# A change to a kernel

A Trainium2 kernel in Tile. Each change is traced through the code before it is run; then its result is given, and at the end why.

## The inputs

From the reference program:

~~~python
D_MODEL = 1024
BATCH = 1
SEQ = 256
DEPTH = 2
DEC_BATCH = 8
DEC_SEQ = 1
PAST_LEN = 1024
PAGE_SIZE = 128
F32 = jnp.float32
RET_HEADS = 4
RET_DK = 128
RET_DV = 128
RET_CHUNK = 128
ROPE_BASE = 10000.0
SSD_HEADS = 16
SSD_HEAD_DIM = 64
SSD_GROUPS = 2
SSD_STATE = 128
SSD_CONV = 4
SSD_CHUNK = 128
SSD_INNER = SSD_HEADS * SSD_HEAD_DIM
SSD_CONV_DIM = SSD_INNER + 2 * SSD_GROUPS * SSD_STATE
SWA_Q_HEADS = 8
SWA_KV_HEADS = 2
SWA_HEAD_DIM = 64
WINDOW = 128
SWA_QBLK = 128
N_BUCKETS = 32
BUCKET_MAX_DIST = 128
D_FF = ((8 * D_MODEL // 3 + 255) // 256) * 256
ALPHA = (2 * DEPTH) ** 0.25
BETA = (8 * DEPTH) ** -0.25
EPS = 1e-5
IN_SIZES = (RET_HEADS * RET_DK, RET_HEADS * RET_DK, RET_HEADS * RET_DV, RET_HEADS * RET_DV,
            SSD_INNER, SSD_CONV_DIM, SSD_HEADS,
            SWA_Q_HEADS * SWA_HEAD_DIM, SWA_KV_HEADS * SWA_HEAD_DIM, SWA_KV_HEADS * SWA_HEAD_DIM,
            3 * D_MODEL)
N_IN = sum(IN_SIZES)
~~~

The reference program's inputs, by name, type and shape:

~~~text
x_prompt: float32 [1, 256, 1024]
x_sample: float32 [8, 1, 1024]
state_ret: float32 [2, 8, 4, 128, 128]
state_ssm: float32 [2, 8, 16, 64, 128]
state_conv: float32 [2, 8, 3, 1536]
cache_swa_k: float32 [2, 8, 128, 2, 64]
cache_swa_v: float32 [2, 8, 128, 2, 64]
w_in: float32 [2, 1024, 8464]
conv_w: float32 [2, 4, 1536]
conv_b: float32 [2, 1536]
dt_bias: float32 [2, 16]
a_log: float32 [2, 16]
d_skip: float32 [2, 16]
ssd_norm_w: float32 [2, 1024]
sinks: float32 [2, 8]
rel_bias: float32 [32, 8]
w_br_ret: float32 [2, 512, 1024]
w_br_ssd: float32 [2, 1024, 1024]
w_br_swa: float32 [2, 512, 1024]
w_out: float32 [2, 1024, 1024]
ln1_g: float32 [2, 1024]
ln1_b: float32 [2, 1024]
ln2_g: float32 [2, 1024]
ln2_b: float32 [2, 1024]
w_ffn_gate: float32 [2, 1024, 2816]
w_ffn_up: float32 [2, 1024, 2816]
w_ffn_down: float32 [2, 2816, 1024]
~~~

## The kernel

This version passes the check below. Parts that the changes do not touch are left out, as marked.

~~~python
import math
from contextlib import ExitStack, nullcontext
import numpy as np
import concourse.bass as bass
import concourse.tile as tile
from concourse import mybir
from concourse._compat import with_exitstack
F32 = mybir.dt.float32
F32R = mybir.dt.float32r
AF = mybir.ActivationFunctionType
ALU = mybir.AluOpType
AX = mybir.AxisListType
PSUM = bass.MemoryType.PSUM
DRAM = bass.MemoryType.DRAM
D = 1024
DEPTH = 2
SEQ = 256
NS = 8
T = SEQ + NS
KB = D // 128
N_IN = 8464
D_FF = 2816
KF = D_FF // 128
ALPHA = (2 * DEPTH) ** 0.25
EPS = 1e-5
PAST = 1024
NEG = -1e30
RSCALE = 128**-0.5
WARM = 32
CONV = 1536
QR, KR, VR, GR, ZZ, XBC, DT, QC, KC, GATE = 0, 512, 1024, 1536, 2048, 3072, 4608, 4624, 5136, 5392
def _bucket(dist):
    n, mx = 32, 128
    e = n // 2
    df = np.maximum(dist, 1).astype(np.float32)
    large = e + (np.log(df / np.float32(e)) / np.float32(math.log(mx / e)) * np.float32(n - e)).astype(np.int32)
    return np.where(dist < e, dist, np.minimum(large, n - 1))
def _constants():
    secs = {}
    p = np.arange(128)
    secs["ident"] = np.eye(128)
    secs["ones"] = np.ones((128, 128))
    half = 64
    inv = (10000.0 ** (-np.arange(half) / half)).astype(np.float32)
    pos = np.concatenate([np.arange(SEQ), np.full(NS, PAST)]).astype(np.float32)
    ang = (pos[None, :] * inv[:, None]).astype(np.float32).astype(np.float64)
    cos, sin = np.cos(ang), np.sin(ang)
    cosf = np.concatenate([cos, cos], 0)
    sinf = np.concatenate([-sin, sin], 0)
    secs["cos"], secs["sin"] = cosf, sinf
    i = np.arange(256)
    c0 = (i[None, :] >= p[:, None]).astype(np.float64)
    secs["mask"] = np.concatenate([c0, c0[:, :128]], 1)
# ... lines 54 to 83 left out
    for k, v in secs.items():
        off[k] = (at, v.shape[1])
        at += v.shape[1]
        cols.append(v)
    return np.ascontiguousarray(np.concatenate(cols, 1).astype(np.float32)), off
_CST, _OFF = _constants()
LOG_GAMMA = [math.log(1.0 - 2.0 ** (-5.0 - h)) for h in range(4)]
class Kern:
    def __init__(self, ctx, tc, a):
        self.ctx, self.tc, self.nc, self.a = ctx, tc, tc.nc, a
        self.last, self.after, self.credit = {}, (), 0
        E = ctx.enter_context
        self.cp = E(tc.tile_pool(name="cp", bufs=1))
        self.xp = E(tc.tile_pool(name="xp", bufs=1))
        self.wp = E(tc.tile_pool(name="wp", bufs=4))
        self.wps, self.nstrip = [self.wp], 0
        self.hp = E(tc.tile_pool(name="hp", bufs=3))
        self.hps, self.nsplit = [self.hp], 0
        self.gp = E(tc.tile_pool(name="gp", bufs=4))
        self.psg = E(tc.tile_pool(name="psg", bufs=4, space=PSUM))
        self.psm = E(tc.tile_pool(name="psm", bufs=4, space=PSUM))
        self.dp = E(tc.tile_pool(name="dp", bufs=2, space=DRAM))
    def mm(self, out, lhsT, rhs, start=True, stop=True):
        return self.nc.tensor.matmul(out, lhsT, rhs, start=start, stop=stop).ins
    def tr(self, out, in_):
        k = in_.shape[0]
        self.nc.tensor.transpose(out, in_, self.c("ident")[:k, :k])
    def c(self, name):
        at, n = _OFF[name]
        return self.cst[:, at : at + n]
    def act(self, out, in_, func=AF.Copy, bias=None, scale=1.0, accum=None):
        kw = {}
        if bias is not None:
            kw["bias"] = bias
        if accum is not None:
            kw["accum_out"] = accum
        i = self.nc.scalar.activation(out=out, in_=in_, func=func, scale=scale, **kw)
        self.last[func] = i.ins
        return i.ins
    def tt(self, out, a, b, op):
        return self.nc.vector.tensor_tensor(out=out, in0=a, in1=b, op=op).ins
    def mul(self, out, a, b):
        self.tt(out, a, b, ALU.mult)
    def add(self, out, a, b):
        self.tt(out, a, b, ALU.add)
    def sub(self, out, a, b):
        self.tt(out, a, b, ALU.subtract)
    def stt(self, out, a, s, b, op0, op1):
        return self.nc.vector.scalar_tensor_tensor(out=out, in0=a, scalar=s, in1=b, op0=op0, op1=op1).ins
    def ts(self, out, a, s1, op0, s2=None, op1=None):
        kw = {"op1": op1} if op1 is not None else {}
        self.nc.vector.tensor_scalar(out=out, in0=a, scalar1=s1, scalar2=s2, op0=op0, **kw)
    def dma(self, out, in_):
        return self.nc.gpsimd.dma_start(out, in_).ins
    def ld(self, out, in_):
        return self.nc.gpsimd.dma_start(out, in_).ins
    def pm(self, name):
        return self.psm.tile([128, 512], F32, tag="m", name=name)
    def pg(self, name):
        return self.psg.tile([128, 512], F32, tag="g", name=name)
    def strip(self, pieces, shape, name):
        pool = self.wps[self.nstrip % len(self.wps)]
        self.nstrip += 1
        t = pool.tile([128, 2048], F32, tag="w", bufs=4 if pool is self.wp else 2, name=name)
        v = t[:, : int(np.prod(shape))]
        if len(shape) == 2:
            v = v.rearrange("p (k c) -> p k c", k=shape[0])
        else:
            v = v.rearrange("p (k g c) -> p k g c", k=shape[0], g=shape[1])
        for lo, hi, ap in pieces:
            if len(shape) == 2:
                self.nc.sync.dma_start(v[lo:hi], ap)
            else:
                for g in range(shape[1]):
                    self.nc.sync.dma_start(v[lo:hi, :, g], ap[:, :, g])
        return v
    def wsplit(self, raw, shape, into=None):
        n = int(np.prod(shape))
        if into is None:
            pool = self.hps[self.nsplit % len(self.hps)]
            self.nsplit += 1
            into = tuple(pool.tile([128, 1024], F32R, tag=t, bufs=3 if pool is self.hp else 1, name=t) for t in ("wh", "wl"))
        h, l = into
        spec = {2: "p (a b) -> p a b", 3: "p (a b c) -> p a b c"}[len(shape)]
        kw = dict(zip("abc", shape))
        kw.pop("abc"[len(shape) - 1])
        hv, lv = h[:, :n].rearrange(spec, **kw), l[:, :n].rearrange(spec, **kw)
        hf = h[:, :n].bitcast(F32).rearrange(spec, **kw)
        with self.tc.high_priority(200):
            self.act(hv, raw)
            self.sub(lv, raw, hf)
        if len(shape) == 3:
            hv = h[:, :n].rearrange("p (a b) -> p a b", a=shape[0])
            lv = l[:, :n].rearrange("p (a b) -> p a b", a=shape[0])
        return hv, lv
    def wsplits(self, raws, shape):
        n = int(np.prod(shape))
        t = [self.hp.tile([128, 1024], F32R, tag=t, bufs=3, name=t) for t in ("wh", "wl")]
        return [self.wsplit(r, shape, tuple(x[:, i * n : (i + 1) * n] for x in t)) for i, r in enumerate(raws)]
    def mm3(self, ps, wh, wl, xh, xl, first, last):
        self.mm(ps, wh, xh, first, False)
        self.mm(ps, wh, xl, False, False)
        self.mm(ps, wl, xh, False, last)
    def xsplit(self, h, l, src):
        self.act(h, src)
        self.sub(l, src, h.bitcast(F32))
    def gemm(self, w, x, ps, first=True, last=True):
        wh, wl = w
        n = len(x)
        for k in range(n):
            self.mm3(ps, wh[:, k], wl[:, k], x[k][0], x[k][1], first and k == 0, last and k == n - 1)
    def load_x(self):
        nc, a, cp = self.nc, self.a, self.cp
        keep = _OFF["onehot"][0]
        self.cst = cp.tile([128, keep], F32, name="cst")
        nc.sync.dma_start(self.cst[:, 0:256], a["cst"][:, 0:256])
        self.xb = [self.xp.tile([128, KB, T + 2], F32R, name=f"x{c}") for c in "hl"]
        self.xw = [tuple(t[:, k] for t in self.xb) for k in range(KB)]
        self.x = [(h[:, :T], lo[:, :T]) for h, lo in self.xw]
        xt = [self.T4("xt")[:, :D] for _ in range(2)]
        xs = self.T4("xts")[:NS, :D]
        nc.sync.dma_start(xt[0], a["x_prompt"][0, 0:128])
        nc.sync.dma_start(xt[1], a["x_prompt"][0, 128:256])
        nc.sync.dma_start(xs, a["x_sample"][:, 0])
        self.neg = cp.tile([128, 128], F32R, name="neg")
        nc.vector.memset(self.neg.bitcast(F32), -1.0 / 128)
        self.par = [None] * DEPTH
        ps = self.pg("ps_warm")
        for _ in range(WARM):
            self.mm(ps[:, :128], self.neg, self.neg)
        bias = self.bias_table()
        next(bias)
        self.queue.append(bias)
        for k in range(KB):
            ps = self.pm("ps_x")
            for c in range(2):
                self.tr(ps[:, c * 128 : (c + 1) * 128], xt[c][:, k * 128 : (k + 1) * 128])
            self.tr(ps[:, SEQ:T], xs[:, k * 128 : (k + 1) * 128])
            with self.tc.high_priority(400):
                self.xsplit(*self.x[k], ps[:, :T])
        self.pump(1)
        self.eps = cp.tile([128, 2], F32, name="eps")
        self.alpha = [cp.tile([128, 128], F32R, name=f"al{c}") for c in "hl"]
        h, lo = self.alpha
        self.act(h, self.c("ident"), scale=ALPHA)
        self.stt(lo, self.c("ident"), ALPHA, h.bitcast(F32), ALU.mult, ALU.subtract)
        nc.vector.memset(self.eps[:, 0:1], EPS)
        nc.vector.memset(self.eps[:, 1:2], 4.0 * EPS)
    def load_const(self):
        nc, a = self.nc, self.a
        keep = _OFF["onehot"][0]
        nc.sync.dma_start(self.cst[:, 256:], a["cst"][:, 256:keep])
    def params(self, l):
        nc, a, cp = self.nc, self.a, self.cp
        slot = self.T2("par_rows")
        rows = slot[:100, :128]
        q = self.ld
        q(rows[0:48], a["conv_w"][l].rearrange("t (b c) -> (t b) c", c=128))
        q(rows[48:60], a["conv_b"][l].rearrange("(b c) -> b c", c=128))
        for n, nm in enumerate(("ln1_g", "ln1_b", "ln2_g", "ln2_b", "ssd_norm_w")):
            q(rows[60 + 8 * n : 68 + 8 * n], a[nm][l].rearrange("(b c) -> b c", c=128))
        ps = self.pm("ps_par")
        self.tr(ps[:, :100], rows)
        t = cp.tile([128, 100], F32, name=f"par{l}")
        self.act(t[:, :60], ps[:, :60], scale=0.5)
        self.act(t[:, 60:], ps[:, 60:100])
        row = slot[:1, 128:184]
        for nm, o, n in (("dt_bias", 0, 16), ("a_log", 16, 16), ("d_skip", 32, 16), ("sinks", 48, 8)):
            q(row[:, o : o + n], a[nm][l : l + 1])
        ph = self.pm("ps_head")
        self.mm(ph[:, 0:56], self.c("ones")[0:1], row)
        hd = cp.tile([128, 16 + 16 + 8 + 8], F32, name=f"head{l}")
        self.act(hd[:, 0:16], ph[:, 0:16])
        self.act(hd[:, 16:32], ph[:, 16:32], AF.Exp)
        for s in range(2):
            P = slice(s * 64, s * 64 + 64)
            self.act(hd[P, 32:40], ph[P, 32 + s : 48 : 2])
        self.act(hd[:, 40:48], ph[:, 48:56])
        self.par[l] = (t, hd)
    def bias_table(self):
        nc, a = self.nc, self.a
        keep = _OFF["onehot"][0]
        cs0 = self.T2("cs0")[:, : _CST.shape[1] - keep]
        self.ld(cs0, a["cst"][:, keep:])
        oh, sel = cs0[:32, 0:129], cs0[:8, 129:257]
        rb = self.S([32, 8], "rb")
        self.ld(rb, a["rel_bias"])
        row = self.T2("brow")[:8, :385]
        nc.gpsimd.memset(row[:, :383], NEG)
        self.ld(row[:, 383:385], a["sinks"].rearrange("l h -> h l"))
        yield
        ps = self.pm("ps_rb")
        self.mm(ps[:8, :129], rb, oh)
        nc.vector.tensor_copy(out=row[:, 127:256], in_=ps[:8, :129])
        self.bias_s = self.cp.tile([128, 131], F32, name="bias_s")
        ps = self.pm("ps_bs")
        self.mm(ps[:, :129], sel, row[:, 127:256])
        self.mm(ps[:, 129:131], sel, row[:, 383:385])
        self.act(self.bias_s, ps[:, :131])
        once = self.dp.tile([8, 383], F32, name="bias_row")
        self.ld(once, row[:, :383])
        self.bias = self.dp.tile([8, 128, 383], F32, name="bias")
        for h in range(0, 8, 4):
            self.ld(self.bias[h : h + 4], once[h : h + 4].unsqueeze(1).to_broadcast([4, 128, 383]))
        yield
    def ln_start(self, l, which):
        self.lnp = self.par[l][0], 60 + 16 * which
        par, g0 = self.lnp
        gb = par[:, g0 : g0 + 16].rearrange("p (b k) -> p k b", b=2)
        h, lo = (t[:, :, T : T + 2] for t in self.xb)
        self.nc.vector.tensor_copy(out=h, in_=gb)
        self.sub(lo, gb, h.bitcast(F32))
        with self.tc.issue_after(self.last[AF.Tanh]):
            self.act(self.rs[:, 0:1], self.eps[:, 0:1], AF.Sqrt)
    def residual(self, m, ps, sums, final=False):
        z, (h, lo) = self.z, self.x[m]
        par, g0 = self.lnp
        if final and m == KB - 1:
            self.pstat = self.pg("ps_sum"), self.pm("ps_var")
            self.by_token(self.pstat[1], sums, stop=False)
            sq = self.gp.tile([128, T], F32, tag="t", name="sq")
            self.act(z[m], ps)
            self.act(sq, z[m], AF.Square)
            self.add(self.s1, self.s1, z[m])
            self.by_token(self.pstat[0], self.s1)
            self.by_token(self.pstat[1], sq, start=False)
            self.act(z[m], z[m], AF.Copy, scale=par[:, g0 + m : g0 + m + 1])
            return
        self.stt(z[m], h.bitcast(F32), ALPHA, ps, ALU.mult, ALU.add)
        self.stt(z[m], lo.bitcast(F32), ALPHA, z[m], ALU.mult, ALU.add)
        if m == 0:
            self.z0 = self.gp.tile([128, T], F32R, tag="z0", bufs=1, name="z0")
# ... lines 316 to 319 left out
            if final:
                self.s1 = self.gp.tile([128, T], F32, tag="s1", bufs=1, name="s1")
                self.act(self.s1, z[0])
        elif m == 1:
            if not final:
                self.s1 = self.gp.tile([128, T], F32, tag="s1", bufs=1, name="s1")
            self.add(self.s1, self.s1 if final else z[0], z[1])
        else:
            self.add(self.s1, self.s1, z[m])
        if sums is not None:
            sq = sums if m == 0 else self.gp.tile([128, T], F32, tag="t", name="sq")
# ... lines 331 to 333 left out
        else:
            if m == 0:
                self.pvar = self.pm("ps_var")
            sq = self.gp.tile([128, T], F32, tag="t", name="sq")
            self.act(sq, z[m], AF.Square)
            self.mm(self.pvar[:, :T], self.c("ones"), sq, m == 0, m == KB - 1)
        g = par[:, g0 + m : g0 + m + 1]
        if final:
            self.act(z[m], z[m], AF.Copy, scale=g)
        else:
            self.act(h, z[m], AF.Copy, scale=g)
            self.stt(lo, z[m], g, h.bitcast(F32), ALU.mult, ALU.subtract)
    def shift(self, ps, first=False):
        self.mm(ps, self.neg, self.z0, first, True)
    def ln_stats(self, sums=None):
        gp = self.gp
# ... lines 350 to 352 left out
        ps = self.pm("ps_mu")
        self.mu_mm = self.mm(ps[:, :T], self.c("ones"), self.s1)
        nmu = self.nmu = gp.tile([128, T], F32, tag="s1", bufs=1, name="nmu")
        r = self.rstd = gp.tile([128, T], F32, tag="z0", bufs=1, name="rstd")
        v = self.pvar[:, :T]
        self.act(r, ps[:, :T], AF.Square, scale=1.0 / D)
        self.act(nmu, ps[:, :T], scale=-1.0 / D)
        self.stt(v, v, 1.0 / D, r, ALU.mult, ALU.subtract)
        self.rsqrt(r, v, 1.0, 0)
        with self.tc.issue_after(self.last[AF.Sqrt]):
            self.act(self.rs[:, 0:1], self.eps[:, 0:1], AF.Tanh)
    def ln_finish(self):
        par, g0 = self.lnp
        for k0 in range(0, KB, 2):
            zb = self.zt[:, k0 * T : (k0 + 2) * T].rearrange("p (k t) -> p k t", k=2)
            self.add(zb, zb, self.nmu.unsqueeze(1).to_broadcast([128, 2, T]))
            split = k0 in (6,)
            if split:
                self.mul(zb, zb, self.rstd.unsqueeze(1).to_broadcast([128, 2, T]))
            for k in (k0, k0 + 1):
                z, (h, lo) = self.z[k], self.x[k]
                g, b = (par[:, o + k : o + k + 1] for o in (g0, g0 + 8))
                if split:
                    self.act(h, z, AF.Identity, bias=b, scale=g)
                    i = self.act(z, z, AF.Identity, bias=b, scale=g)
                else:
                    self.stt(z, z, g, self.rstd, ALU.mult, ALU.mult)
                    i = self.act(h, z, AF.Identity, bias=b)
                    j = self.stt(lo, z, b, h.bitcast(F32), ALU.add, ALU.subtract)
            if split:
                h, lo = (t[:, k0 : k0 + 2, :T] for t in self.xb)
                j = self.tt(lo, zb, h.bitcast(F32), ALU.subtract)
        self.normed = i, j
    def unnormed(self, w, after=True):
        ps = self.pg("ps_z")
        with self.tc.issue_after(self.mu_mm) if after else nullcontext():
            self.gemm(w, self.xw, ps[:, : T + 2])
        wc = self.gp.tile([128, 2], F32, tag="wc", bufs=4, name="wc")
        v = self.gp.tile([128, T], F32, tag="t", name="v")
        with self.tc.high_priority(200):
            self.act(wc, ps[:, T : T + 2])
            self.stt(v, self.nmu, wc[:, 0:1], ps[:, :T], ALU.mult, ALU.add)
            self.mul(v, v, self.rstd)
            self.act(v, v, AF.Identity, bias=wc[:, 1:2])
        return v
    def rsqrt(self, out, v, scale, eps):
        self.act(out, v, AF.Sqrt, bias=self.eps[:, eps : eps + 1], scale=scale)
        self.nc.vector.reciprocal(out=out, in_=out)
    def pump(self, n):
        self.credit = self.credit % 1 + n
        while self.credit >= 1 and self.queue:
            g = self.queue[0]
            try:
                with ExitStack() as es:
                    for i in self.after:
                        es.enter_context(self.tc.issue_after(i))
                    pri = {'ssd_decay': -100, 'ssd': -50, 'ret': 100, 'updates': -100}.get(g.__name__)
                    if pri:
                        es.enter_context(self.tc.high_priority(pri))
                    next(g)
            except StopIteration:
                self.queue.pop(0)
            self.credit -= 1
    def drain(self, g):
        while g in self.queue:
            self.pump(1)
    def layer(self, l):
        a, tc = self.a, self.tc
        self.rs = self.gp.tile([128, 8], F32, tag="rs", bufs=1, name="rs")
        self.queue = []
        with ExitStack() as es:
            self.mx = es.enter_context(tc.tile_pool(name=f"mx_{l}", bufs=1, reuse_waits="tile"))
            self.st = self.mx
            self.mixers(l)
        with ExitStack() as es:
            self.fp = es.enter_context(tc.tile_pool(name=f"fp_{l}", bufs=1, reuse_waits="tile"))
# ... lines 429 to 432 left out
    def slot(self, tag, cols, bufs, name, dt=F32):
        return self.mx.tile([128, cols], dt, tag=tag, bufs=bufs, name=name)
    def E8(self, name):
        return self.xp.tile([128, 8 * T], F32, tag="e8", bufs=2, name=name)
    def E4(self, name):
        return self.slot("e4", 4 * T, 3, name)
    def E2(self, name):
        return self.slot("e2", 2 * T, 1, name)
    def E1(self, name):
        return self.slot("e1", T, 4, name)
    def T8(self, name, dt=F32):
        return self.slot("t8", 8 * T, 3, name, dt)
    def T4(self, name):
        return self.slot("t4", 4 * T, 3, name)
    def T2(self, name):
        return self.slot("t2", 2 * T, 6, name)
    def T1(self, name):
        return self.slot("t1", T, 4, name)
    def ST(self, name):
        return self.slot("stg", 512, 2, name)
    def SI(self, name):
        return self.st.tile([128, 4 * T], F32, tag="in", bufs=2, name=name)
    def SO(self, name):
        return self.st.tile([128, 4 * T], F32, tag="out", bufs=2, name=name)
    def S(self, shape, name, tag=None):
        return self.mx.tile(shape, F32, tag=tag or name, bufs=1, name=name)
    def win(self, l, c0, n):
        return self.a["w_in"][l][:, c0 : c0 + n].rearrange("(k p) c -> p k c", p=128)
    def mixers(self, l):
        nc, a = self.nc, self.a
        ucol = lambda raw, u: raw[:, :, u * 128 : (u + 1) * 128]
        self.L = l
        def unit(raw, u):
            w = self.wsplit(ucol(raw, u), (8, 128))
            ps = self.pg("ps_u")
            self.gemm(w, self.x, ps[:, :T])
            return ps
        def halves(c0, n, name, pieces, shape):
            pss = [self.pg("ps_u") for _ in range(n)]
            for i in range(2):
                raw = self.strip([(0, 128, self.win(l, c0, n * 128)[:, 4 * i : 4 * i + 4])], (4, n * 128), name)
                for u in range(0, n, 2):
                    ws = self.wsplits([pieces(raw, u + v) for v in range(2)], shape)
                    if n == 2:
                        for k in range(4):
                            for v in range(2):
                                x = self.x[4 * i + k]
                                self.mm3(pss[v][:, :T], *(w[:, k] for w in ws[v]), *x, i + k == 0, i == 1 and k == 3)
                        continue
                    for v in range(2):
                        self.gemm(ws[v], self.x[4 * i : 4 * i + 4], pss[u + v][:, :T], i == 0, i == 1)
            return pss
        def units(c0, n, name, done, unnormed=False):
            for i in range(0, n, 2):
                raw = self.strip([(0, 128, self.win(l, c0 + i * 128, 256))], (8, 256), name)
                if unnormed:
                    for u in range(2):
                        done(i + u, self.unnormed(self.wsplit(ucol(raw, u), (8, 128)), u > 0))
                    continue
                for u in range(2):
                    ps = unit(raw, u)
                    with self.tc.high_priority(300):
                        done(i + u, ps)
                    self.pump(self.rate)
        self.rate = 1
        if l == 0:
            self.load_x()
# ... lines 500 to 504 left out
        if l == 0:
            for u, ps in enumerate(halves(KC, 2, "w_kv", ucol, (4, 128))):
                put_kv(u, ps)
            head = lambda raw, t: raw.rearrange("p k (g t d) -> p k g t d", g=2, t=4)[:, :, :, t]
            pss = halves(QC, 4, "w_qc", head, (4, 2, 64))
            self.params(0)
            for t, ps in enumerate(pss):
                put_qc(t, ps)
                self.pump(1)
        else:
            units(KC, 2, "w_kv", put_kv, True)
        for i in range(2 if l else 0):
            raw = self.strip(
                [(0, 128, wq[:, :, :, i * 128 : (i + 1) * 128])],
                (8, 2, 128),
                "w_qc",
            )
            for u in range(2):
                put_qc(2 * i + u, self.unnormed(self.wsplit(raw[:, :, :, u * 64 : (u + 1) * 64], (8, 2, 64))))
                self.pump(1)
        swa = self.swa(l)
        self.queue.append(swa)
        rd = self.S([128, 8, 16], "w_dt", "lgs")
        self.ld(rd, self.win(l, DT, 16))
        self.conv_prep(l)
        if l == 0:
# ... lines 531 to 535 left out
        if l > 0:
            with self.tc.high_priority(100):
                self.ln_finish()
        units(VR + 256, 2, "w_v", lambda u, ps: put(u + 2, ps))
# ... lines 540 to 545 left out
        wd = self.hp.tile([128, 1024], F32R, tag="wh", name="wd")
# ... lines 547 to 549 left out
        self.act(wd3[:, :, 0:16], rd)
        self.sub(wd3[:, :, 16:32], rd, wdf[:, :, 0:16])
        ps = self.pg("ps_dt")
        for k in range(KB):
            self.mm(ps[:, :T], wd3[:, k], self.x[k][0], k == 0, False)
            self.mm(ps[:, :T], wd3[:, k], self.x[k][1], False, k == KB - 1)
        dtf = self.S([32, T], "dtf")
        self.act(dtf, ps[:32, :T])
# ... lines 558 to 567 left out
        self.mix = None
        ws = a["w_br_swa"][l].rearrange("(g t d) c -> g d t c", g=2, d=64)
        half = lambda w, s: w[:, :, s * 512 : s * 512 + 512]
        self.branch(l, 2, 4, [lambda s: [(0, 64, half(ws[0], s)), (64, 128, half(ws[1], s))]], [swa], lambda: self.chl)
        self.rate = 2
        wr = a["w_br_ret"][l].rearrange("(k p) c -> p k c", p=128)
        def br(s, between=None):
            self.branch(l, 0, 4, [lambda s: [(0, 128, half(wr, s))]], [ret], lambda: self.rhl, (s,), between)
        def gate_y(m, ps):
            zt = self.E1("zt")
            self.silu2(zt, ps[:, :T])
            xm = xs[:, m * T : (m + 1) * T]
            self.mul(xm, xm, zt)
        def finish(g):
            for m in range(4 * g, 4 * g + 4, 2):
                while self.heads < 2 * m + 4:
                    self.pump(1)
                units(ZZ + m * 128, 2, "w_z", lambda u, ps: gate_y(m + u, ps))
            norm = self.ssd_norm(l, g)
            self.queue.append(norm)
            return norm
# ... lines 589 to 600 left out
        self.zt = zt
        self.z = [zt[:, m * T : (m + 1) * T] for m in range(KB)]
        mx = []
        for m in range(KB):
            h, lo = mh[:, m * T : (m + 1) * T], ml[:, m * T : (m + 1) * T]
            self.act(h, mix[m], scale=0.5)
            self.stt(lo, mix[m], 0.5, h.bitcast(F32), ALU.mult, ALU.subtract)
            mx.append((h, lo))
        self.ln_start(l, 0)
        wo = a["w_out"][l].rearrange("(k p) c -> p k c", p=128)
        for s in range(4):
            raw = self.strip([(0, 128, wo[:, :, s * 256 : s * 256 + 256])], (8, 256), "w_o")
            for u in range(2):
                w = self.wsplit(ucol(raw, u), (8, 128))
                ps = self.pg("ps_o")
                m = 2 * s + u
# ... lines 617 to 623 left out
    def branch(self, l, gi, kk, loads, gens, hl, parts=(0, 1), between=None):
        first = self.mix is None
        if first:
            mt = self.E8("mix")
            self.mix = [mt[:, m * T : (m + 1) * T] for m in range(KB)]
        per, n = 8 // kk, len(loads)
        for s in parts:
            ths, pss = [], {}
            for i in range(2):
                graw = self.strip([(0, 128, self.win(l, GATE + gi * 1024 + (2 * s + i) * 256, 256))], (8, 256), "w_gate")
                for u in range(2):
# ... lines 635 to 637 left out
                    th = self.gp.tile([128, T], F32, tag="th", bufs=5, name="th")
# ... lines 639 to 643 left out
            for g, (load, gen) in enumerate(zip(loads, gens)):
# ... lines 645 to 647 left out
                for u in range(0, 4, per):
                    w = self.wsplit(wraw[:, :, u * 128 : (u + per) * 128], (kk, per * 128))
                    for v in range(u, u + per):
# ... lines 651 to 659 left out
                        else:
                            t = self.gp.tile([128, T], F32, tag="t", name="brt")
# ... lines 662 to 664 left out
    def silu2(self, out, ps):
        th = self.gp.tile([128, T], F32, tag="t", name="th2")
        self.act(th, ps, AF.Tanh, scale=0.5)
        self.stt(out, th, 1.0, ps, ALU.add, ALU.mult)
    def rope(self, out, ps):
        sw, t = self.E1("sw"), self.E1("rt")
        self.act(sw[0:64], ps[64:128, :T])
        self.act(sw[64:128], ps[0:64, :T])
        self.mul(t, ps[:, :T], self.c("cos"))
        self.mul(sw, sw, self.c("sin"))
        self.add(out, t, sw)
# ... lines 676 to 679 left out
        ps = self.pm("ps_conv")
# ... lines 681 to 694 left out
    def conv(self, l, m, ps, out):
        par = self.par[l][0]
        acc, th = self.E1("cacc"), self.E1("cth")
        self.act(acc, ps[:, :T], AF.Identity, bias=par[:, 48 + m : 49 + m], scale=par[:, 36 + m : 37 + m])
        self.act(self.craw[:, :, m], ps[:, 253:256])
        self.act(self.craws[:, :, m], ps[:, 256:264])
        for s in range(1, 4):
            w = par[:, (3 - s) * 12 + m : (3 - s) * 12 + m + 1]
            self.stt(acc[:, s:256], ps[:, 0 : 256 - s], w, acc[:, s:256], ALU.mult, ALU.add)
        self.add(acc[:, 256:264], acc[:, 256:264], self.spre[:, m])
        self.act(th, acc, AF.Tanh)
        self.stt(out, th, 1.0, acc, ALU.add, ALU.mult)
    def ssd_decay(self, l, dtf):
# ... lines 708 to 710 left out
        ps = self.pm("ps_dt")
# ... lines 712 to 738 left out
        ps = self.pm("ps_cs")
# ... lines 740 to 750 left out
        ps = self.pm("ps_cst")
# ... lines 752 to 754 left out
        scr = self.dp.tile([32, 128], F32, tag="scr_cs", name="scr_cs")
# ... lines 756 to 759 left out
        ps = self.pm("ps_pk")
# ... lines 761 to 769 left out
        dd = self.dd = self.gp.tile([128, 2, 8, NS], F32, tag="dd", bufs=1, name="dd")
# ... lines 771 to 773 left out
    def ssd(self, l):
# ... lines 775 to 778 left out
        B = lambda g: bc[:, g * T : (g + 1) * T]
        C = lambda g: bc[:, (2 + g) * T : (3 + g) * T]
        dt, dw, ncs, ce, scr = self.decay
        dd = self.dd
        ps = self.pm("ps_craw")
# ... lines 784 to 791 left out
        xd = self.xd = self.gp.tile([128, 8, NS], F32, tag="xd", bufs=1, name="xd")
        self.mul(xd, xs3[:, :, SEQ:T], dd[:, 0])
        yield
        ps = self.pm("ps_bct")
# ... lines 796 to 799 left out
        scb = self.scb = self.dp.tile([NS, 512], F32, tag="scr_bc", name="scr_bc")
# ... lines 801 to 804 left out
        ps = self.pm("ps_cbs")
# ... lines 806 to 808 left out
        ps = self.pm("ps_bt")
# ... lines 810 to 821 left out
        for s in range(2):
            xw = self.T4("xw")
            for c in range(2):
# ... lines 825 to 827 left out
                for dst, o, w in ((xdt, c * 1024 + s * 512, dt), (xw, c * 512, dw)):
                    self.mul(
                        dst[:, o : o + 512].rearrange("p (h d) -> p h d", h=8),
                        ps.rearrange("p (h d) -> p h d", h=8),
                        w[:, c * 16 + s * 8 : c * 16 + s * 8 + 8].unsqueeze(2).to_broadcast([128, 8, 64]),
                    )
                yield
# ... lines 835 to 854 left out
        def load_state(b):
            s0, bb = self.SI("s0")[:, :1024], self.T1("cb")[:, :256]
            self.ld(
                s0.rearrange("p (m n) -> p m n", m=8),
                a["state_ssm"][l, b].rearrange("(m two) p n -> (two p) m n", two=2),
            )
            self.ld(bb, scb[b, 256:512].partition_broadcast(128))
            loaded.append((s0, bb))
        def load_sums(h):
            csb = self.T2("csb")
            for c in range(2):
                self.ld(
                    csb[:, c * 256 : (c + 1) * 256],
                    scr[c * 16 + h : c * 16 + h + 2].rearrange("h i -> (h i)").partition_broadcast(128),
                )
            return csb
        load_state(0)
        nxt = load_sums(0)
        for h in range(16):
# ... lines 874 to 878 left out
            if h % 2 == 0:
                py, ws = self.pm("ps_y"), []
            r, L = self.T1("r"), self.T2("L")
            c0 = csb[:, hh * 128 : hh * 128 + 128]
            c1 = csb[:, 256 + hh * 128 : 256 + hh * 128 + 128]
            self.act(r[:, 0:128], c0, AF.Relu, bias=ncs[:, h : h + 1])
            self.act(r[:, 128:256], c1, AF.Relu, bias=ncs[:, 16 + h : 17 + h])
            self.act(L[:, 128:256], c1, AF.Exp, bias=ce[:, h : h + 1], scale=-1.0)
            L3 = L[:, :384].rearrange("p (b i) -> p b i", b=3)
            self.act(L3[:, 0:3:2], r[:, :256].rearrange("p (b i) -> p b i", b=2), AF.Exp, scale=-1.0)
            self.mul(L[:, :384], L[:, :384], cbm[:, g * 384 : (g + 1) * 384])
            ws.append(L)
            if h % 2:
                for c, n in ((0, 0), (1, 128)):
                    for s in range(2):
                        o, x0 = s * 64, c * 1024 + (h - 1 + s) * 64
                        w = ws[s][:, 256:384] if c else ws[s][:, 0:256]
                        self.mm(py[o : o + 64, n:256], xdt[:, x0 : x0 + 64], w, c == 0, c == 1)
                m = h // 2
# ... lines 898 to 918 left out
            if h == 7:
                self.mul(ycol, ycol, dd[:, 1])
                for g in range(2):
                    self.mul(
                        xcb[:, 4 * g : 4 * g + 4],
                        xd[:, 4 * g : 4 * g + 4],
                        cbs[:, g].unsqueeze(1).to_broadcast([128, 4, NS]),
                    )
                self.add(ycol, ycol, xcb)
# ... lines 928 to 933 left out
    def ssd_norm(self, l, g):
# ... lines 935 to 939 left out
        for m in range(4 * g, 4 * g + 4):
# ... lines 941 to 943 left out
            if acc is None:
                acc = sq
            else:
                self.add(acc, acc, sq)
        ps = self.pm("ps_rms")
# ... lines 949 to 952 left out
        for m in range(4 * g, 4 * g + 4):
            xm = xs[:, m * T : (m + 1) * T]
            self.stt(xm, xm, par[:, 92 + m : 93 + m], r, ALU.mult, ALU.mult)
            h, lo = (yt[:, (o + m % 4) * T : (o + m % 4 + 1) * T] for o in (0, 4))
            self.xsplit(h, lo, xm)
            self.yhl.append((h, lo))
            if m % 2:
                yield
    def swa(self, l):
# ... lines 962 to 967 left out
        ps = self.pm("ps_ct")
        self.tr(ps[:, 0:128], vT[:, 0:128])
        self.tr(ps[:, 128:256], vT[:, 128:256])
        self.tr(ps[:, 256:384], kT[:, 128:256])
        self.act(tok[:, :384], ps[:, :384])
        ps = self.pm("ps_cts")
        self.tr(ps[:NS, 0:128], kT[:, SEQ:T])
        self.tr(ps[:NS, 128:256], vT[:, SEQ:T])
        kvs = self.S([NS, 256], "kvs")
        self.act(kvs, ps[:NS, :256])
        for src, dst, new, o in ((256, "o_k_p", "o_k_s", 0), (128, "o_v_p", "o_v_s", 128)):
            self.dma(a[dst][l, 0].rearrange("w g d -> w (g d)"), tok[:, src : src + 128])
            self.dma(a[new][l][:, 127].rearrange("b g d -> b (g d)"), kvs[:, o : o + 128])
        yield
        h4 = self.T8("chl", F32R)
        ch = h4[:, : 4 * T].rearrange("p (t n) -> p t n", t=4)
        cl = h4[:, 4 * T :].rearrange("p (t n) -> p t n", t=4)
        self.chl = [(ch[:, t], cl[:, t]) for t in range(4)]
        pos = [self.pm("ps_po0"), self.pm("ps_po1")]
        lgs, dens = [], []
        biases = []
        for half in range(2):
            lgs.append(self.T8("lg")[:, :1536])
            bias = self.T4("bias_t")[:, :1024].rearrange("p (h j) -> p h j", h=4)
            o = self.bias.offset + half * 4 * 128 * 383 + 127
            self.ld(bias, bass.AP(tensor=self.bias.tensor, offset=o, ap=[[382, 128], [128 * 383, 4], [1, 256]]))
            biases.append(bias)
        for t in range(4):
            pss = [self.pm("ps_sc") for _ in range(2)]
            for j, n in ((0, 128), (128, 256)):
                for half in range(2):
                    P = slice(half * 64, half * 64 + 64)
                    self.mm(pss[half][:, j : j + n], qc3[P, t, j : j + 128], kT[P, 0:n])
            o = t * 384
            for ps, lg, bias in zip(pss, lgs, biases):
                self.stt(lg[:, o : o + 128], ps[:, :128], 0.125, bias[:, t, 128:256], ALU.mult, ALU.add)
                self.stt(lg[:, o + 128 : o + 384], ps[:, 128:384], 0.125, bias[:, t], ALU.mult, ALU.add)
            yield
        for half in range(2):
            lg = lgs[half]
            mx = self.S([128, 4, 3], f"mx{half}")
            nm = self.S([128, 4, 2], f"nm{half}")
            den = self.S([128, 4, 2], f"den{half}")
            dens.append(den)
            es = self.S([128, 4, 2], f"es{half}")
            sk = sinks[:, half * 4 : half * 4 + 4]
            nc.vector.tensor_reduce(
                out=mx.rearrange("p t c -> p (t c)"), in_=lg.rearrange("p (c j) -> p c j", j=128), axis=AX.X, op=ALU.max
            )
            self.tt(nm[:, :, 0], mx[:, :, 0], sk, ALU.max)
            self.tt(nm[:, :, 1], mx[:, :, 1], mx[:, :, 2], ALU.max)
            self.tt(nm[:, :, 1], nm[:, :, 1], sk, ALU.max)
            self.sub(es, sk.unsqueeze(2).to_broadcast([128, 4, 2]), nm)
            self.ts(nm, nm, -1.0, ALU.mult)
            self.act(es, es, AF.Exp)
            for t in range(4):
                o = t * 384
                self.act(lg[:, o : o + 128], lg[:, o : o + 128], AF.Exp, bias=nm[:, t, 0:1], accum=den[:, t, 0:1])
                self.act(lg[:, o + 128 : o + 384], lg[:, o + 128 : o + 384], AF.Exp, bias=nm[:, t, 1:2], accum=den[:, t, 1:2])
            self.add(den, den, es)
            nc.vector.reciprocal(out=den, in_=den)
            yield
            P = slice(half * 64, half * 64 + 64)
            lq = lg.rearrange("p (t j) -> p t j", t=4)
            self.mul(lq[:, :, 0:128], lq[:, :, 0:128], den[:, :, 0:1].to_broadcast([128, 4, 128]))
            self.mul(lq[:, :, 128:384], lq[:, :, 128:384], den[:, :, 1:2].to_broadcast([128, 4, 256]))
            yield
            pT = []
# ... lines 1036 to 1046 left out
        for c in range(2):
            pv = pos[c].rearrange("p (t i) -> p t i", t=4)
            s = slice(c * 128, (c + 1) * 128)
            self.act(ch[:, :, s], pv)
            self.sub(cl[:, :, s], pv, ch[:, :, s].bitcast(F32))
        yield
        kc, vc, KT = self.T4("kcache"), self.T4("vcache"), self.T4("KT")
        kc3 = kc[:, :1024].rearrange("p (b n) -> p b n", b=8)
        vc3 = vc[:, :1024].rearrange("p (b n) -> p b n", b=8)
        KT3 = KT[:, :1024].rearrange("p (b n) -> p b n", b=8)
        self.kv_ld = self.ld(kc3, a["cache_swa_k"][l].rearrange("b w g d -> w b (g d)"))
        self.ld(vc3, a["cache_swa_v"][l].rearrange("b w g d -> w b (g d)"))
        for s in range(2):
            ps = self.pm("ps_KT")
# ... lines 1061 to 1068 left out
        for k in range(2):
            s = slice(4 * k, 4 * k + 4)
            for half in range(2):
                P = slice(half * 64, half * 64 + 64)
# ... lines 1073 to 1076 left out
            self.mul(
                qn.rearrange("p (j c) -> p j c", j=4)[:, :, 8 * k : 8 * k + 8],
                qz3[:, s, 8 * k : 8 * k + 8],
                kT[:, SEQ + 4 * k : SEQ + 4 * k + 4].unsqueeze(2).to_broadcast([128, 4, 8]),
            )
        ps = self.pm("ps_ss")
        for b in range(NS):
            P = slice(b % 4 * 32, b % 4 * 32 + 32)
# ... lines 1085 to 1090 left out
        sk = self.bias_s[:, 129 + l : 130 + l]
        self.tt(st[:, 0:1], st[:, 0:1], sk, ALU.max)
        self.sub(st[:, 1:2], sk, st[:, 0:1])
        self.ts(st[:, 0:1], st[:, 0:1], -1.0, ALU.mult)
        self.act(st[:, 1:2], st[:, 1:2], AF.Exp)
        self.act(lg, lg, AF.Exp, bias=st[:, 0:1], accum=st[:, 2:3])
        self.add(st[:, 2:3], st[:, 2:3], st[:, 1:2])
        nc.vector.reciprocal(out=st[:, 2:3], in_=st[:, 2:3])
        self.ts(lg, lg, st[:, 2:3], ALU.mult)
        yield
        ps = self.pm("ps_pp")
# ... lines 1102 to 1112 left out
        ps = self.pm("ps_so")
        self.mm(ps[:, 0:128], ndt, kvs[:, 128:256], True, False)
        for b in range(NS):
            P = slice(b % 4 * 32, b % 4 * 32 + 32)
# ... lines 1117 to 1122 left out
        for half in range(2):
            P = slice(half * 64, half * 64 + 64)
            src = heads[P, half * 4 : half * 4 + 4, 0:2]
            hv, lv = (x[P, :, SEQ:T].rearrange("p t (k j) -> p t k j", k=2) for x in (ch, cl))
            self.act(hv, src)
            self.sub(lv, src, hv.bitcast(F32))
        yield
    def ret(self, l):
# ... lines 1131 to 1135 left out
        for c in range(2):
# ... lines 1137 to 1141 left out
            self.mul(
                kd[:, c * 512 : (c + 1) * 512].rearrange("p (h d) -> p h d", h=4),
                ps2.rearrange("p (h d) -> p h d", h=4),
                self.c("kdec")[:, c * 4 : c * 4 + 4].unsqueeze(2).to_broadcast([128, 4, 128]),
            )
            yield
        ps = self.pm("ps_vs")
# ... lines 1149 to 1152 left out
        scv = self.scv = self.dp.tile([NS, 512], F32, tag="scr_v", name="scr_v")
        self.ld(scv, vs)
        ps = self.pm("ps_rs")
# ... lines 1156 to 1165 left out
        def load_state(h):
            s0 = self.SI("rs0")[:, :1024]
            with self.tc.issue_after(self.kv_ld):
                self.ld(s0.rearrange("p (b v) -> p b v", b=8), a["state_ret"][l][:, h].rearrange("b k v -> k b v"))
            loaded.append(s0)
# ... lines 1171 to 1190 left out
        for h in range(4):
# ... lines 1192 to 1194 left out
            for b in range(NS):
                t = h * 8 + b
                P = slice(b % 4 * 32, b % 4 * 32 + 32)
# ... lines 1198 to 1204 left out
        self.ks = self.gp.tile([128, 32], F32, tag="ks", bufs=1, name="ks")
# ... lines 1206 to 1208 left out
        ps = self.pm("ps_qkv")
# ... lines 1210 to 1229 left out
        half = self.eps[:, 1:2]
# ... lines 1231 to 1261 left out
        yield
    def caches(self, l, after):
        a = self.a
        with self.tc.issue_after(after):
            self.dma(a["o_conv_s"][l][:, 0:2], a["state_conv"][l][:, 1:3])
            for src, dst in (("cache_swa_k", "o_k_s"), ("cache_swa_v", "o_v_s")):
                self.dma(a[dst][l][:, 0:127], a[src][l][:, 1:128])
    def updates(self, l):
        a, dd, xd, scv = self.a, self.dd, self.xd, self.scv
        def load(i):
            s0 = self.SI("s0")[:, :1024]
            bb = self.fp.tile([128, 1024], F32, tag="vb", bufs=2, name="vb")
# ... lines 1274 to 1316 left out
    def ffn(self, l):
# ... lines 1318 to 1320 left out
        hh = [self.fp.tile([128, T], F32R, name=f"fh{l}_{f}") for f in range(KF)]
        hl = [self.fp.tile([128, T], F32R, name=f"fl{l}_{f}") for f in range(KF)]
        self.queue.append(self.updates(l))
        for s in range(0, KF, 2):
# ... lines 1325 to 1327 left out
            for u in range(2):
# ... lines 1329 to 1340 left out
                t = self.fp.tile([128, T], F32, tag="ft", bufs=4, name="ft")
# ... lines 1342 to 1352 left out
        sums = self.fp.tile([128, T], F32, name="sums")
# ... lines 1354 to 1358 left out
        for s in range(2):
# ... lines 1360 to 1362 left out
            if s == 1 and final:
                gm, br = self.fp.tile([128, 1024], F32, tag="vb", bufs=2, name="gm"), self.SI("br")[:, :D]
                bs = self.fp.tile([128, 256], F32, name="bs")
# ... lines 1366 to 1389 left out
        self.after = ()
# ... lines 1391 to 1394 left out
    def turn(self, m):
# ... lines 1396 to 1402 left out
        for k in (4, 5, 6) if m == 6 else (m,):
# ... lines 1404 to 1413 left out
            self.mm(self.pys[P, q], z[:, T - 32 : T], self.c("ident"), k % 2 == 0, False)
    def by_token(self, out, src, start=True, stop=True):
        w = self.c("ones")[:, 0:1]
        for c in range(2):
            with self.tc.issue_after(i) if c else nullcontext():
                i = self.mm(out[:, c : c + 1], src[:, c * 128 : (c + 1) * 128], w, start and c == 0, False)
        with self.tc.issue_after(i):
            for j in range(4):
                self.mm(out[j * 32 : j * 32 + 32, 2:3], src[:, T - 32 : T], w, False, stop)
    def output(self, sums, gm, br, bs):
        a, nc = self.a, self.nc
        ps, pq = self.pstat
# ... lines 1426 to 1432 left out
        st = self.fp.tile([128, 3, 3], F32, name="stat")
# ... lines 1434 to 1452 left out
@with_exitstack
def hybrid_trunk(ctx: ExitStack, tc: tile.TileContext, a):
    k = Kern(ctx, tc, a)
    for l in range(DEPTH):
        k.layer(l)
_INS = [
# ... lines 1459 to 1463 left out
_OUTS = [
# ... lines 1465 to 1470 left out
def kernel(**inputs):
# ... lines 1472 to 1480 left out
    for name, v in given.items():
        v = _np.ascontiguousarray(v)
        arrays[f"in_{name}_dram"] = v
        args[name] = nc.dram_tensor(f"in_{name}_dram", v.shape, _mybir.dt.from_np(v.dtype), kind="ExternalInput").ap()
    for i, (name, shape) in enumerate(_OUTS):
        args[name] = nc.dram_tensor(f"out_{i}_dram", shape, _mybir.dt.float32, kind="ExternalOutput").ap()
# ... lines 1487 to 1491 left out
~~~

## The check

Each version is built for the chip and then run in the instruction-level simulator with its race detector on. The run must end, and the outputs must be finite and agree with the reference within bounds. A version can fail by a data race, a semaphore race, a deadlock, NaN or inf, wrong values, a read of memory that it has not written, or a refusal by the build. The simulator fills memory that was never written with NaN and refuses most reads of bytes that still belong to an earlier tile. Tile gives a tile its slot at its first write; tiles of one tag take their slots in the order in which the code first writes them, while other ready work may be reordered; a deadlock over slots is found when the kernel is built.

## Change 1, to the kernel above

~~~diff
--- before.py
+++ after.py
@@ -26,7 +26,7 @@
 PAST = 1024
 NEG = -1e30
 RSCALE = 128**-0.5
-WARM = 32
+WARM = 9
 CONV = 1536
 QR, KR, VR, GR, ZZ, XBC, DT, QC, KC, GATE = 0, 512, 1024, 1536, 2048, 3072, 4608, 4624, 5136, 5392
 def _bucket(dist):
@@ -185,8 +185,7 @@
         self.mm(ps, wh, xl, False, False)
         self.mm(ps, wl, xh, False, last)
     def xsplit(self, h, l, src):
-        self.act(h, src)
-        self.sub(l, src, h.bitcast(F32))
+        return self.act(h, src), self.tt(l, src, h.bitcast(F32), ALU.subtract)
     def gemm(self, w, x, ps, first=True, last=True):
         wh, wl = w
         n = len(x)
@@ -210,18 +209,22 @@
         self.par = [None] * DEPTH
         ps = self.pg("ps_warm")
         for _ in range(WARM):
-            self.mm(ps[:, :128], self.neg, self.neg)
+            self.mm(ps.rearrange("p (a b) -> p a b", a=4), self.neg, self.neg.unsqueeze(1).to_broadcast([128, 4, 128]))
         bias = self.bias_table()
         next(bias)
         self.queue.append(bias)
         for k in range(KB):
+            if k == KB - 1:
+                self.pump(1)
             ps = self.pm("ps_x")
             for c in range(2):
                 self.tr(ps[:, c * 128 : (c + 1) * 128], xt[c][:, k * 128 : (k + 1) * 128])
             self.tr(ps[:, SEQ:T], xs[:, k * 128 : (k + 1) * 128])
             with self.tc.high_priority(400):
-                self.xsplit(*self.x[k], ps[:, :T])
-        self.pump(1)
+                i = self.xsplit(*self.x[k], ps[:, :T])
+            if k == 3:
+                first = i
+        self.after = first
         self.eps = cp.tile([128, 2], F32, name="eps")
         self.alpha = [cp.tile([128, 128], F32R, name=f"al{c}") for c in "hl"]
         h, lo = self.alpha
@@ -275,16 +278,17 @@
         ps = self.pm("ps_rb")
         self.mm(ps[:8, :129], rb, oh)
         nc.vector.tensor_copy(out=row[:, 127:256], in_=ps[:8, :129])
+        once = self.dp.tile([8, 383], F32, name="bias_row")
+        self.ld(once, row[:, :383])
+        self.bias = [self.dp.tile([4, 128, 383], F32, name=f"bias{h}") for h in range(2)]
+        for h in range(2):
+            self.ld(self.bias[h], once[4 * h : 4 * h + 4].unsqueeze(1).to_broadcast([4, 128, 383]))
+        yield
         self.bias_s = self.cp.tile([128, 131], F32, name="bias_s")
         ps = self.pm("ps_bs")
         self.mm(ps[:, :129], sel, row[:, 127:256])
         self.mm(ps[:, 129:131], sel, row[:, 383:385])
         self.act(self.bias_s, ps[:, :131])
-        once = self.dp.tile([8, 383], F32, name="bias_row")
-        self.ld(once, row[:, :383])
-        self.bias = self.dp.tile([8, 128, 383], F32, name="bias")
-        for h in range(0, 8, 4):
-            self.ld(self.bias[h : h + 4], once[h : h + 4].unsqueeze(1).to_broadcast([4, 128, 383]))
         yield
     def ln_start(self, l, which):
         self.lnp = self.par[l][0], 60 + 16 * which
@@ -472,7 +476,11 @@
             for i in range(2):
                 raw = self.strip([(0, 128, self.win(l, c0, n * 128)[:, 4 * i : 4 * i + 4])], (4, n * 128), name)
                 for u in range(0, n, 2):
-                    ws = self.wsplits([pieces(raw, u + v) for v in range(2)], shape)
+                    with ExitStack() as es:
+                        for j in self.after:
+                            es.enter_context(self.tc.issue_after(j))
+                        ws = self.wsplits([pieces(raw, u + v) for v in range(2)], shape)
+                    self.after = ()
                     if n == 2:
                         for k in range(4):
                             for v in range(2):
@@ -989,8 +997,8 @@
         for half in range(2):
             lgs.append(self.T8("lg")[:, :1536])
             bias = self.T4("bias_t")[:, :1024].rearrange("p (h j) -> p h j", h=4)
-            o = self.bias.offset + half * 4 * 128 * 383 + 127
-            self.ld(bias, bass.AP(tensor=self.bias.tensor, offset=o, ap=[[382, 128], [128 * 383, 4], [1, 256]]))
+            b = self.bias[half]
+            self.ld(bias, bass.AP(tensor=b.tensor, offset=b.offset + 127, ap=[[382, 128], [128 * 383, 4], [1, 256]]))
             biases.append(bias)
         for t in range(4):
             pss = [self.pm("ps_sc") for _ in range(2)]
~~~

### Trace

1. The hunks, in order.
- `WARM` goes from 32 to 9.
- `xsplit` now returns two instruction handles, the `act` and the vector subtract.
- `load_x`: each warm matmul covers all 512 columns of `ps_warm` (tag "g") and reads `neg` broadcast four times. `pump(1)` moves from after the k loop to the top of trip k = 7. The handles of k = 3 go into `self.after`.
- `bias_table`: the `once` and `bias` DMAs move ahead of `bias_s`, a yield is added, and `bias` becomes two DRAM tiles [4, 128, 383] in `dp`.
- `halves`: `wsplits` runs under `issue_after` for each handle, then `self.after = ()`.
- `swa`: the skewed access pattern takes its tensor from `self.bias[half]`.

2. Warm matmul. The output is `ps.rearrange("p (a b) -> p a b", a=4)` of a [128, 512] F32 tile, so shape [128, 4, 128]. The moving operand is `self.neg.unsqueeze(1).to_broadcast([128, 4, 128])`, the same shape.
Is a 512-column output legal? 512 × 4 B = 2048 B, exactly one bank, and the Trainium skill's PSUM page allows one bank per matmul. The moving operand's limit is 128×512, which is also met exactly.
The steps of the moving operand are partition, (0, 4), (1, 128). Dim 0 carries the partitions and the later dims are element steps, as the skill's SBUF page requires. The stationary operand is still 128×128.
Is `neg` written first? Yes: `nc.vector.memset(self.neg.bitcast(F32), -1.0 / 128)` covers all 128 columns and stands before the loop. Each matmul has start=True, and nothing reads `ps_warm`, so its values do not matter. Its slot in "g" frees after the ninth matmul. `.rearrange` on a PSUM tile and `.unsqueeze(1).to_broadcast` on an SBUF tile both occur in other printed lines.

3. `xsplit`. `self.act` ends in `return i.ins` and `self.tt` returns `.ins`. `self.tt(l, src, h.bitcast(F32), ALU.subtract)` is what `sub` expands to, with the same operands. The callers in `swa`/`ssd_norm` style code ignore the return value. One VectorE input is PSUM and the other SBUF, within the limit of one PSUM tensor input.

4. The moved pump. Before the loop `next(bias)` runs to the first yield: `cs0`, `rb`, `brow`, the memset, and the load of columns 383:385.
Trips k = 0..6 take `ps_x` tiles in "m" (4 slots) and release each after its split. At k = 7, `credit % 1 + 1` is 1 and the queue is [bias], so one segment runs. `self.after` is still () there, so no edges are added.
"m" is now first written in the order x0..x6, rb, x7. Could `ps_rb` stall `ps_x7` for ever? `ps_rb` needs only the `rb` and `cs0` loads, issued in the first segment, and one of four slots. Its reader is the `tensor_copy` into `row[:, 127:256]`. None of those needs x7, so x7 is at worst late.

5. The reordered segment. `once` is loaded from `row[:, :383]`. Who wrote those bytes? The memset wrote 0:383 and the `tensor_copy` overwrote 127:256 two lines earlier, so every byte is written before the DMA in code order, and Tile tracks the tile's dependencies.
The loads of `self.bias[h]` read `once[4 * h : 4 * h + 4]`: rows 0..3, then 4..7. Together they cover all eight heads, as before.
Are `bias0` and `bias1` separate memory? `xb` builds xh and xl the same way in a bufs=1 pool and keeps both live. Here `bias0` and `bias1` are likewise two tiles with names of their own. No later allocation within the printed lines uses these names.

6. The extra yield. Which pump now writes `bias_s`? In layer 0, after the qc `halves`, the loop of four `put_qc` calls pumps once each.
Pump at t = 0: the segment with `ps_bs` and `bias_s`. Pump at t = 1: StopIteration, and bias is popped. At t = 2 and 3 the queue is empty and the `while` ends.
Formerly t = 0 already popped it. `self.queue.append(swa)` follows the loop, so in both versions swa starts at the head of an empty queue, and its pacing is unchanged. If the left-out lines 500 to 504 pump, the segment only runs earlier.
The first printed read of `bias_s` is `sk = self.bias_s[:, 129 + l : 130 + l]`, deep in swa. It comes after the write.

7. Longer lifetimes. `sel` (in `cs0`) and `row` are now read after `params(0)` has taken `par_rows`. Tag "t2" has six slots; cs0, brow and par_rows make three. `ps_par` and `ps_head` come before `ps_bs` in "m", and their readers are printed in `params` with no dependency on `bias_s`. No slot cycle forms. `row[:, 383:385]` is not touched by the `tensor_copy`, so the second matmul reads the sinks as before.

8. The handles. `first` is set at k = 3 and the loop always reaches it. The first kv `wsplits` traces four ScalarE acts... correction: it traces two `wsplit` calls, so two acts and two subtracts. `issue_after(act)` puts an edge on the acts and `issue_after(tt)` on the vector ones.
Can the edge point backwards? x3's split is traced earlier and needs `xt`, `xs`, `ident` and a "m" slot. None of those waits on a weight split, since `hp` tiles and strips feed only the GEMM. The three slots of "wh"/"wl" are delayed, not blocked.
The edges are NoSync and add order only; the real dependencies of raw, `h` and `l` remain tracked by Tile. The loop variable is `j`, so the strip index `i` is intact.

9. Staleness of `self.after`. It is cleared after the first `wsplits`, and layer 0 always calls `halves(KC, ...)`. Layer 1 does not call `halves`, so it cannot wipe a value there. `ffn` manages its own; its setting lines are left out, but its `self.after = ()` is printed. A pump in lines 500 to 504 would see the x3 edges, which also point to earlier instructions.

10. The skewed read. For i = 127, head 3, j = 255: 127 + 127·382 + 3·49024 + 255 = 127 + 48514 + 147072 + 255 = 195968. The tile holds 4·49024 = 196096 elements, so it is in bounds.
Element 127 + 382·i + j is row i, column 127 + j − i, the same as the old index within a half. The old `half * 4 * 128 * 383` is now the choice of tile. Is the hand-built pattern still tied to its writer? It names `b.tensor` and `b.offset` of the tile that `self.ld(self.bias[h], ...)` wrote in full, so half 0 waits for one DMA and half 1 for the other. In layer 1 the same tiles are read again with no rewrite.

11. Weighing. No printed line gives a fault. The riskiest new access is the skewed read of `self.bias[half]`, closed by the full-tile DMA from `once` and the bound 195968 < 196096. A smaller doubt is the broadcast moving operand of the warm matmul, closed by its 512 columns and legal steps. The forecast is that the version passes.

Verdict before the run: it passes the check (chance of passing: 91 in 100).

### Result

The version passed the check. It also gave the right result on a Trainium2 chip.

## Why change 1 passed

A near version read memory that it had not written, or went out of bounds:

~~~text
RuntimeError: Attempt to read data for sbuf tensor xh_84 (id: 8) accessed memory that's uninitialized
~~~

From that version to this one:

~~~diff
--- before.py
+++ after.py
@@ -222,5 +222,8 @@
             self.tr(ps[:, SEQ:T], xs[:, k * 128 : (k + 1) * 128])
             with self.tc.high_priority(400):
-                self.after = self.xsplit(*self.x[k], ps[:, :T]) if k < 4 else self.after
+                i = self.xsplit(*self.x[k], ps[:, :T])
+            if k == 3:
+                first = i
+        self.after = first
         self.eps = cp.tile([128, 2], F32, name="eps")
         self.alpha = [cp.tile([128, 128], F32R, name=f"al{c}") for c in "hl"]
~~~

The eight trips of the x loop must each fill one block of `xh` and `xl`. The call `i = self.xsplit(*self.x[k], ps[:, :T])` stands outside any condition, so it runs for k = 0 to 7. Only the keeping of the handles is conditional: `if k == 3: first = i`.

The near version wrote `self.after = self.xsplit(*self.x[k], ps[:, :T]) if k < 4 else self.after`. A Python conditional expression evaluates only the chosen branch, so for k = 4 to 7 no split is issued and those blocks stay unwritten. `halves` reads them in its second pass, `x = self.x[4 * i + k]` with i = 1. The message names `xh_84` as uninitialized, which fits. The first reader is likely the kv matmul on `self.x[4]`, as the message names no instruction. The rule comes from Python and from the simulator's message.

The line `self.after = first` after the loop also leaves `self.after` at `()` during the pump at k = 7, so the bias segment takes no extra edges. What those edges would do alone is not run.

The trace in hindsight. The forecast was right. Step 4 comes nearest to the deciding fact: it gives each `ps_x` tile a split and notes that `self.after` is still (). No step says outright that all eight blocks of x are written, which is the real risk.

Step 3 is false in "The callers in `swa`/`ssd_norm` style code": `swa` prints no call of `xsplit`; the printed callers are `load_x` and `ssd_norm`.

The recounts hold: 2048 bytes, 195968 against 196096, two acts and two subtracts. Steps 6 and 9 leave pumps in the left-out lines open. The result settles the broadcast moving operand of step 2 and the split bias tiles.

To carry over. When a call that writes a tile is rewritten to keep its returned handles, check that the write still runs on every trip and that only the keeping of the handles is conditional.
